# A change to a kernel

A Trainium2 kernel in Tile. Each change is traced through the code before it is run; then its result is given, and at the end why.

## The inputs

From the reference program:

~~~python
D_MODEL = 1024
BATCH = 1
SEQ = 128
DEPTH = 1
DEC_BATCH = 1
DEC_SEQ = 512
PAST_LEN = 128
F32 = jnp.float32
GRID_W = 64
DA_HEADS = 4
DA_HEAD_DIM = 64
DA_WIDTH = DA_HEADS * 2 * DA_HEAD_DIM
ROPE_PAIRS_PER_AXIS = DA_HEAD_DIM // 4
ROPE_BASE = 10000.0
Q_BLOCK = 128
RW_HEADS = 8
RW_HEAD_DIM = 64
RW_WIDTH = RW_HEADS * RW_HEAD_DIM
DECAY_LORA = 64
AAA_LORA = 64
GATE_LORA = 128
RW_COLS = 3 * RW_WIDTH + DECAY_LORA + AAA_LORA + GATE_LORA
RW_LNX_EPS = 64e-5
N_IN = 3 * DA_WIDTH + RW_COLS + 2 * D_MODEL
D_FF = 2816
CONV_W = 3
LN_EPS = 1e-5
ALPHA = (2.0 * DEPTH) ** 0.25
BETA = (8.0 * DEPTH) ** -0.25
kernel_name = 'hybrid_diffattn_birwkv7_prefix_dit_step'
_drawn_inputs = setup_inputs
def setup_inputs(seed: int = 0) -> dict:
    key = jax.random.key(seed)
    ks = iter(jax.random.split(key, 48))
    def nrm(shape, scale):
        return scale * jax.random.normal(next(ks), shape, F32)
    L = DEPTH
    D = D_MODEL
    return {
        'x_prompt': nrm((BATCH, SEQ, D), 1.0),
        'x_sample': nrm((DEC_BATCH, DEC_SEQ, D), 1.0),
        'cache_k': nrm((DEC_BATCH, L, PAST_LEN, DA_HEADS, 2, DA_HEAD_DIM), 1.0),
        'cache_v': nrm((DEC_BATCH, L, PAST_LEN, DA_HEADS, 2 * DA_HEAD_DIM), 1.0),
        'state_rwkv': nrm((DEC_BATCH, L, 2, RW_HEADS, RW_HEAD_DIM, RW_HEAD_DIM), 0.1),
        'c': nrm((DEC_BATCH, D), 1.0),
        'c_ctx': nrm((D,), 1.0),
        'w_ada': nrm((L, D, 6 * D), D ** -0.5),
        'b_ada': nrm((L, 6 * D), 0.02),
        'w_in': nrm((L, D, N_IN), D ** -0.5),
        'rw_mu': jax.random.uniform(next(ks), (L, 2, RW_COLS), F32, 0.0, 0.5),
        'rw_w0': nrm((L, 2, RW_WIDTH), 0.5),
        'rw_w_up': nrm((L, 2, DECAY_LORA, RW_WIDTH), 0.5 * DECAY_LORA ** -0.5),
        'rw_a0': nrm((L, 2, RW_WIDTH), 0.3),
        'rw_a_up': nrm((L, 2, AAA_LORA, RW_WIDTH), AAA_LORA ** -0.5),
        'rw_g_up': nrm((L, GATE_LORA, RW_WIDTH), GATE_LORA ** -0.5),
        'rw_k_k': 0.85 + nrm((L, RW_WIDTH), 0.05),
        'rw_k_a': 1.0 + nrm((L, RW_WIDTH), 0.05),
        'rw_r_k': nrm((L, RW_HEADS, RW_HEAD_DIM), 0.1),
        'rw_lnx_g': 1.0 + nrm((L, RW_WIDTH), 0.05),
        'rw_lnx_b': nrm((L, RW_WIDTH), 0.02),
        'da_lambda': nrm((L, 4, DA_HEAD_DIM), 0.1),
        'da_subln_g': 1.0 + nrm((L, 2 * DA_HEAD_DIM), 0.05),
        'w_o_attn': nrm((L, DA_WIDTH, D), DA_WIDTH ** -0.5),
        'w_o_rwkv': nrm((L, RW_WIDTH, D), RW_WIDTH ** -0.5),
        'w_out': nrm((L, D, D), BETA * D ** -0.5),
        'ln1_g': 1.0 + nrm((L, D), 0.05),
        'ln1_b': nrm((L, D), 0.02),
        'w_up': nrm((L, D, 2 * D_FF), D ** -0.5),
        'conv_w': nrm((L, CONV_W, D_FF), CONV_W ** -0.5),
        'conv_b': nrm((L, D_FF), 0.02),
        'w_down': nrm((L, D_FF, D), BETA * D_FF ** -0.5),
        'ln2_g': 1.0 + nrm((L, D), 0.05),
        'ln2_b': nrm((L, D), 0.02),
    }
def setup_inputs(seed=0):
    import zlib
    import numpy as np
    out = dict(_drawn_inputs(seed))
    spreads = {}
    factors = {'state_rwkv': 8.0,
     'rw_lnx_g': 8.0,
     'rw_lnx_b': 48.707,
     'da_lambda': 2.856,
     'da_subln_g': 8.0,
     'ln1_b': 2.996,
     'conv_b': 8.0,
     'ln2_b': 2.844}
    for name, (base, spread) in spreads.items():
        noise = np.random.default_rng([zlib.crc32(name.encode()), seed]).standard_normal(out[name].shape)
        drawn = base * np.exp(spread * noise) if base else spread * noise
        out[name] = __import__('jax').numpy.asarray(drawn.astype(out[name].dtype))
    for name, factor in factors.items():
        out[name] = (out[name] * factor).astype(out[name].dtype)
    return out
~~~

## The kernel

This version passes the check below. Parts that the changes do not touch are left out, as marked.

~~~python
import math
from contextlib import ExitStack
import numpy as np
import concourse.bass as bass
import concourse.tile as tile
from concourse import mybir
from concourse.masks import make_identity
from concourse._compat import with_exitstack
F32 = mybir.dt.float32
F32R = mybir.dt.float32r
AF = mybir.ActivationFunctionType
ALU = mybir.AluOpType
AX = mybir.AxisListType
PSUM = bass.MemoryType.PSUM
# ... lines 15 to 25 left out
NCH = 10
CH = 64
# ... lines 28 to 60 left out
def tile_layer(ctx, tc, x_prompt, x_sample, cache_k, cache_v, state_rwkv, c, c_ctx, w_ada, b_ada, w_in,
# ... lines 62 to 66 left out
    def chain(prev, bi):
        if prev is not None:
            tc.add_manual_dep(bi.ins, prev.ins.name,
# ... lines 70 to 74 left out
    psD = ctx.enter_context(tc.tile_pool(name="psD", bufs=2, space=PSUM))
# ... lines 76 to 79 left out
    vecs0 = [("cc", c_ctx, 8), ("c", c, 8), ("bsh", b_ada[0:D], 8), ("bsc", b_ada[D:2 * D], 8)]
# ... lines 81 to 100 left out
        ps = pool.tile([P, 512], F32, name="ps_v", **kw)
# ... lines 102 to 109 left out
    def ada_steps(c0, n, load, ps, small):
        prev = [None]
        wd = n // 4
        bank = [ps]
        def step(kb):
            wa = load(w_ada[kb * P:(kb + 1) * P, c0:c0 + n])
            if bank[0] is None:
                bank[0] = psD.tile([P, 512], F32, name="ps_d")
            elif callable(bank[0]):
                bank[0] = bank[0]()
            ps = bank[0]
            for j in range(4):
                prev[0] = chain(prev[0], nc.tensor.matmul(ps[32 * j:32 * j + 32, 0:wd], s32[:, kb, :], wa[:, j * wd:(j + 1) * wd],
                                start=kb == 0, stop=kb == KB - 1))
        def finish():
            bias, adas, ps = small("ada_b"), small("adas"), bank[0]
# ... lines 126 to 138 left out
        return [lambda kb=kb: step(kb) for kb in range(KB)] + [finish]
# ... lines 140 to 149 left out
    def load_w(src, kb, ncol=P, lo_eng=None, pin=lambda i: i):
        slabs = []
        for s0 in range(0, kb, SLAB):
# ... lines 153 to 157 left out
            nc.scalar.copy(out=wh, in_=ws)
            (lo_eng or nc.gpsimd).tensor_tensor(out=wl, in0=ws, in1=wh.bitcast(F32), op=ALU.subtract)
            slabs.append((s0, n, wh, wl))
        return slabs
    order = [False, None]
    def pq(bi):
        if order[0]:
            order[1] = chain(order[1], bi)
        return bi
    def dense(*args):
        for _ in dense_steps(*args):
            pass
    def dense_steps(slabs, kb, xh, xl, evac, extra=0, new=None):
        pss = [None, None]
        for s0, n, wh, wl in slabs:
            for hf in range(2):
                sl = slice(hf * (HALF + extra), extra + (hf + 1) * HALF)
# ... lines 175 to 177 left out
                for k in range(n):
                    g = s0 + k
                    for z, (w, x) in enumerate(((wh, xh), (wh, xl), (wl, xh))):
                        pq(nc.tensor.matmul(pd, w[:, k, :], x[:, g, sl], start=g == 0 and z == 0, stop=g == kb - 1 and z == 2))
                        if k < n - 1 or z < 2 or s0 + n < kb:
                            yield 1
                if s0 + n == kb:
                    evac(hf, pd)
                    yield 1
    def split(hi, lo, src, lo_eng=None):
        nc.scalar.copy(out=hi, in_=src)
# ... lines 189 to 202 left out
    def project_in(w, evac, scale=1.0, new=None):
        def ev(hf, pd):
            if hf == 0:
                ev.bs = const.tile([P, 2], F32, name="bs", tag="bs", bufs=2)
                nc.vector.tensor_scalar(out=ev.bs, in0=pd[:, 0:2], scalar1=scale, scalar2=None, op0=ALU.mult)
                evac(slice(0, TP), pd[:, 2:2 + TP], ev.bs[:, 0:1])
                evac(slice(TP, HALF), pd[:, 2 + TP:2 + HALF], ev.bs[:, 1:2])
            else:
                evac(slice(HALF, T), pd, ev.bs[:, 1:2])
        yield from dense_steps(w, KB, hh, hl, ev, 2, new)
    W_RW = 1536
    psR = mixin.enter_context(tc.tile_pool(name="psR", bufs=1, space=PSUM))
    def bank(pool, tag, bufs=1):
        return pool.tile([P, 512], F32, name="ps_" + tag, tag=tag, bufs=bufs)
# ... lines 217 to 222 left out
    scm = cb.tile([P, NCH, 65], mybir.dt.bfloat16, name="scm")
# ... lines 224 to 230 left out
    with tc.tile_pool(name="start", bufs=1) as sp, tc.tile_pool(name="psS", bufs=2, space=PSUM) as psS:
# ... lines 232 to 248 left out
        def ada1(ps, was, turned, dst, bias):
            n = len(was)
            prev = None
            for q, wa in enumerate(was):
                for k in range(4):
                    for j in range(4):
                        kb = 4 * (j // 2) + k
                        prev = chain(prev, pq(nc.tensor.matmul(ps[32 * j:32 * j + 32, q * P:(q + 1) * P], s32[:, kb, :],
                                     wa[:, kb, (j % 2) * P:(j % 2 + 1) * P], start=k == 0, stop=k == 3)))
            adas = sp.tile([P, n * P], F32, name="adas", tag=f"adas{n}", bufs=2 if n == 1 else 1)
            nc.scalar.copy(out=adas, in_=ps[:, 0:n * P])
            for q in range(n):
                pq(nc.tensor.transpose(out=turned[:, q * P:(q + 1) * P], in_=adas[:, q * P:(q + 1) * P], identity=ident))
# ... lines 262 to 266 left out
        def first_dense(b, pss, kbs):
            for hf in range(2):
                sl = slice(2 + hf * HALF, 2 + (hf + 1) * HALF)
                for kb in kbs:
                    for z, (w, x) in enumerate(((wfh, hh), (wfh, hl), (wfl, hh))):
                        pq(nc.tensor.matmul(pss[hf][:, 0:HALF], w[:, kb, b, :], x[:, kb, sl], start=kb == 0 and z == 0, stop=kb == KB - 1 and z == 2))
# ... lines 273 to 276 left out
        cv = vec("cc", 0, 16)
# ... lines 278 to 282 left out
        pss = [[psD.tile([P, 512], F32, name="ps_d") for _ in range(2)], [bank(psR, "m", 2) for _ in range(2)]]
        for q in range(4):
# ... lines 285 to 290 left out
            for k2 in range(2):
                kb = 2 * q + k2
                px, pe = bank(psR, "ch", 2), ps[:, (2 + k2) * P:(3 + k2) * P]
                for b in range(5):
                    pq(nc.tensor.transpose(out=px[:, b * P:(b + 1) * P] if b < 4 else pe, in_=xt[:, b, k2 * P:(k2 + 1) * P], identity=ident))
# ... lines 296 to 305 left out
        for b in range(2):
            nc.scalar.copy(out=raw[b][:, 1:129], in_=pss[b][0][:, 0:TP])
            nc.scalar.copy(out=raw[b][:, 131:323], in_=pss[b][0][:, TP:HALF])
            nc.scalar.copy(out=raw[b][:, 323:643], in_=pss[b][1][:, 0:HALF])
        ps, ps2 = (psS.tile([P, 512], F32, name="ps_ada", tag="ada") for _ in range(2))
# ... lines 311 to 315 left out
        ps = psS.tile([P, 512], F32, name="ps_ada", tag="ada")
        prev = None
        for n, (s, w) in enumerate(((shh, wfh), (shh, wfl), (shl, wfh))):
            for kb in range(KB):
                prev = chain(prev, pq(nc.tensor.matmul(ps[0:32, :], s[:, kb, :], w[:, kb].rearrange("p b n -> p (b n)"),
                                                    start=n == 0 and kb == 0, stop=n == 2 and kb == KB - 1)))
        nc.scalar.copy(out=shb[0:32, :], in_=ps[0:32, :])
        ps = psS.tile([P, 512], F32, name="ps_ada", tag="ada")
        for b in range(4):
            pq(nc.tensor.transpose(out=ps[:, b * 32:(b + 1) * 32], in_=shb[0:32, b * P:(b + 1) * P], identity=ident[0:32, 0:32]))
# ... lines 326 to 340 left out
        firsts = [[psD.tile([P, 512], F32, name="ps_d") for _ in range(2)], [bank(psR, "m", 2) for _ in range(2)]]
# ... lines 342 to 344 left out
    def token_shift(blk, out, pool, first=None, new=None):
# ... lines 346 to 350 left out
        if first is None:
            yield from project_in(load_w(w_in[:, W_RW + blk * P:W_RW + (blk + 1) * P], KB), evac, new=new)
        elif first > 1:
            ps = firsts[first - 2]
            for v, cols, src in ((0, slice(0, TP), ps[0][:, 0:TP]), (1, slice(TP, HALF), ps[0][:, TP:HALF]), (1, slice(HALF, T), ps[1][:, 0:HALF])):
# ... lines 356 to 368 left out
    def behind(n, f):
        later.append([n, f])
    def pull(n):
        for _ in range(n):
            if next(flow[0], None) is None:
                while later:
                    later.pop(0)[1]()
                return False
            for x in later:
                x[0] -= 1
            while later and later[0][0] <= 0:
                later.pop(0)[1]()
        return True
# ... lines 382 to 386 left out
    def need(i, key):
        while key not in R[i] and pull(1):
# ... lines 389 to 391 left out
    FB = 8
    rp = rwctx.enter_context(tc.tile_pool(name="rp", bufs=1, reuse_waits="tile"))
    def ft(name, w=T):
        return rp.tile([P, 650], F32, name=name, tag="f", bufs=FB)[:, 0:w]
    lwf = ft("lwf")
    for _ in token_shift(12, lwf, rp, 0):
        pass
    nc.scalar.activation(out=lwf[0:64, :], in_=lwf[0:64, :], func=AF.Tanh)
    for x, o in ((xw, 0), (xa, 64)):
        here, there = slice(o, o + 64), slice(64 - o, 128 - o)
        nc.scalar.copy(out=x[here, :], in_=lwf[here, :])
        nc.vector.tensor_copy(out=x[there, :], in_=x[here, :])
        nc.vector.tensor_tensor(out=lw[here, :], in0=lwf[here, :], in1=x[here, :].bitcast(F32), op=ALU.subtract)
    for _ in token_shift(13, sg, rp, 1):
# ... lines 406 to 408 left out
    R = [dict() for _ in range(4)]
    def rw_a(i):
        cs = slice(i * P, (i + 1) * P)
# ... lines 412 to 414 left out
        ups_ = rp.tile([P, 2, 2, P], F32R, name="ups", tag="ups", bufs=UPB)
        for z, o in ((0, 0), (1, 64)):
            here, there = slice(o, o + 64), slice(64 - o, 128 - o)
            nc.scalar.copy(out=ups_[here, z], in_=upw[here])
            nc.gpsimd.tensor_tensor(out=ups_[there, z], in0=upw[here], in1=ups_[here, z].bitcast(F32), op=ALU.subtract)
        gup = cb.tile([P, P], F32, name="gup", tag="gup", bufs=2)
        nc.sync.dma_start(out=gup, in_=rw_g_up[:, cs])
        st_in = cb.tile([64, 2, 2, 64], F32, name="st_in", tag="st_in", bufs=2)
        for d in range(2):
            nc.sync.dma_start(out=st_in[:, d], in_=state_rwkv[d, 2 * i:2 * i + 2].rearrange("h v k -> v h k"))
        r, kr = (rp.tile([P, T], F32, name=n_, tag="rk", bufs=2) for n_ in ("r", "kr"))
        v = rp.tile([P, T], F32, name="v", tag="v", bufs=2)
        R[i].update(r=r, kr=kr, v=v, upw=ups_, gup=gup, st_in=st_in)
        yield from token_shift(4 + i, kr, rp, 2 if i == 0 else None, None if i == 0 else newx())
        yield from token_shift(i, r, rp, 3 if i == 0 else None, None if i == 0 else newx())
        R[i].update(rk_in=1)
        yield from token_shift(8 + i, v, rp, None, newx())
        R[i].update(v_in=1)
    def rsqrt_heads(x, op, floor):
        ps = bank(psR, "m", 2)
        for b in range(5):
            pq(nc.tensor.matmul(ps[:, 2 * b:2 * b + 2], x[:, b * P:(b + 1) * P], bones[:, 0:P:64], start=True, stop=True))
        rn = rp.tile([P, 5, 2], F32, name="rn", tag="rn", bufs=2)
        nc.vector.tensor_scalar(out=rn, in0=ps[:, 0:10].rearrange("p (b e) -> p b e", e=2), scalar1=floor, scalar2=None, op0=op)
        for b0, b1 in RNB:
            nc.gpsimd.tensor_tensor(out=rn[:, b0:b1], in0=rn[:, b0:b1], in1=mhalf.unsqueeze(2).broadcast_to([P, b1 - b0, 2]), op=ALU.pow)
        return rn
    def spread(rn):
        rx = ft("rx").rearrange("p (b m) -> p b m", m=P)
        for b0, b1 in RNB:
            (nc.scalar.copy if RXA == 1 else nc.gpsimd.tensor_copy if RXA == 2 else nc.vector.tensor_copy)(
                out=rx[:, b0:b1].rearrange("p b (e m) -> p b e m", e=2), in_=rn[:, b0:b1].unsqueeze(3).broadcast_to([P, b1 - b0, 2, CH]))
        for hf in range(2):
            ps = bank(psR, "m", 2)
            for t0, n, b, o in ((0, 128, 0, 0), (128, 128, 1, 0), (256, 64, 2, 0), (0, 64, 2, 64), (64, 128, 3, 0), (192, 128, 4, 0))[3 * hf:3 * hf + 3]:
                pq(nc.tensor.matmul(ps[:, t0:t0 + n], rx[:, b, :], ident[:, o:o + n], start=True, stop=True))
            yield ps
    PE_ = [nc.vector if ch == "v" else nc.gpsimd for ch in PRE]
    def rw_b(i):
        r, kr, v, upw = (R[i][k] for k in ("r", "kr", "v", "upw"))
# ... lines 455 to 460 stand in the diff
        for hf, ps in enumerate(spread(rn)):
            sl = slice(hf * HALF, (hf + 1) * HALF)
            nc.vector.scalar_tensor_tensor(out=kk[:, sl], in0=kr[:, sl], scalar=vec("kk", i), in1=ps[:, 0:HALF], op0=ALU.mult, op1=ALU.mult)
            yield 1
        AR = [rp.tile([P, NCH, 2, CH], F32, name=f"AR{d}", tag=f"ar{d}", bufs=2) for d in range(2)]
        BK = [rp.tile([P, NCH, 2, CH], F32, name=f"BK{d}", tag="bk", bufs=2) for d in range(2)]
        gs = rp.tile([P, 2, 12], F32, name="gs", tag="gs", bufs=2)
        nc.gpsimd.memset(gs, 0.0)
        kfs = []
        r3, kk3 = (t.rearrange("p (c s) -> p c s", s=CH) for t in (r, kk))
        for d in range(2):
            ld = rp.tile([P, NCH, 65], F32, name="ld", tag="f", bufs=FB)
            ta = ft("ta")
            for hf in range(2):
                sl = slice(hf * HALF, (hf + 1) * HALF)
                ps = bank(psR, "m", 2)
                pq(nc.tensor.matmul(ps[:, 0:HALF], upw[:, 0, d, :], xw[:, sl], start=True, stop=False))
                pq(nc.tensor.matmul(ps[:, 0:HALF], upw[0:64, 0, d, :], lw[0:64, sl], start=False, stop=True))
                nc.scalar.activation(out=ld[:, 5 * hf:5 * hf + 5, 1:65], in_=ps[:, 0:HALF].rearrange("p (c s) -> p c s", s=CH), func=AF.Tanh, scale=0.5, bias=hw0[:, 4 * d + i:4 * d + i + 1])
                ps = bank(psR, "m", 2)
                pq(nc.tensor.matmul(ps[:, 0:HALF], upw[:, 1, d, :], xa[:, sl], start=True, stop=False))
                pq(nc.tensor.matmul(ps[:, 0:HALF], upw[64:128, 1, d, :], lw[64:128, sl], start=False, stop=True))
                nc.scalar.activation(out=ta[:, sl], in_=ps[:, 0:HALF], func=AF.Tanh, scale=0.5, bias=ha0[:, 4 * d + i:4 * d + i + 1])
                yield 1
            nc.gpsimd.memset(ld[:, :, 0:1], 0.0)
            nc.vector.tensor_scalar(out=ld[:, :, 1:65], in0=ld[:, :, 1:65],
                                    scalar1=-0.5 * EH, scalar2=-0.5 * EH, op0=ALU.mult, op1=ALU.add)
            yield 1
            E = ld
            nc.vector.tensor_tensor_scan(out=E.rearrange("p c s -> p (c s)"), data0=scm.rearrange("p c s -> p (c s)"),
                                         data1=ld.rearrange("p c s -> p (c s)"), initial=0.0, op0=ALU.mult, op1=ALU.add)
            yield 1
            mid, tot = E[:, :, 32], E[:, :, 64]
            tm = rp.tile([P, NCH], F32, name="tm", tag="tm", bufs=2)
            nc.vector.tensor_tensor(out=tm, in0=tot, in1=mid, op=ALU.subtract)
# ... lines 496 to 503 left out
            md = rp.tile([P, NCH], F32, name="md", tag="md", bufs=2)
            nc.vector.tensor_copy(out=md, in_=mid)
            Ec = E
            PE_[0].tensor_tensor(out=Ec, in0=E, in1=md.unsqueeze(2).broadcast_to([P, NCH, 65]), op=ALU.subtract)
            yield 1
            big = rp.tile([P, NCH, 65], F32, name="big", tag="f", bufs=FB)
            sgn = 1.0 if d == 0 else -1.0
            inc = slice(1, 65) if d == 0 else slice(0, 64)
            exc = slice(0, 64) if d == 0 else slice(1, 65)
# ... lines 513 to 515 left out
            yield 1
            rev = slice(None, None, 1 if d == 0 else -1)
            PE_[1].tensor_tensor(out=AR[d][:, :, 0, rev], in0=kk3, in1=big[:, :, exc], op=ALU.mult)
            PE_[2].tensor_tensor(out=AR[d][:, :, 1, :], in0=r3, in1=big[:, :, inc], op=ALU.mult)
            yield 1
            nb = BK[d][:, :, 0, rev]
            nc.vector.scalar_tensor_tensor(out=nb, in0=ta.rearrange("p (c s) -> p c s", s=CH), scalar=1.0, in1=kk3, op0=ALU.add, op1=ALU.mult)
            yield 1
            nc.vector.scalar_tensor_tensor(out=nb, in0=nb, scalar=-0.5, in1=inv, op0=ALU.mult, op1=ALU.mult)
            yield 1
            nc.vector.tensor_scalar(out=ta, in0=ta, scalar1=hka[:, i:i + 1], scalar2=hka1[:, i:i + 1], op0=ALU.mult, op1=ALU.add)
            kf = ta
            PE_[3].tensor_tensor(out=kf, in0=kr, in1=ta, op=ALU.mult)
            yield 1
            kfs.append(kf)
            nc.vector.tensor_tensor(out=BK[d][:, :, 1, rev], in0=kf.rearrange("p (c s) -> p c s", s=CH), in1=inv, op=ALU.mult)
            yield 1
        nc.scalar.activation(out=gs, in_=gs, func=AF.Exp)
        bon = kfs[0]
        PE_[4].tensor_tensor(out=bon, in0=kfs[0], in1=kfs[1], op=ALU.add)
        nc.vector.scalar_tensor_tensor(out=bon, in0=bon, scalar=vec("rk", i), in1=r, op0=ALU.mult, op1=ALU.mult)
        vrev = ft("vrev")
        nc.scalar.copy(out=vrev.rearrange("p (c s) -> p c s", s=CH), in_=v.rearrange("p (c s) -> p c s", s=CH)[:, :, ::-1])
        R[i].update(AR=AR, BK=BK, gs=gs, bon=bon, vrev=vrev)
        yield 1
    def rw_c(i):
        AR, BK, v, vrev = (R[i][k] for k in ("AR", "BK", "v", "vrev"))
        MS = rp.tile([P, 4 * NCH, P], F32, name="MS", tag="ms")
        for j in range(5):
            pss = [bank(psR, "m", 2), bank(psR, "ch", 2)]
            prev = None
            for q in range(4):
                d, cc = (4 * j + q) // NCH, (4 * j + q) % NCH
                for e in range(2):
                    hs = slice(64 * e, 64 * e + 64)
                    prev = chain(prev, pq(nc.tensor.matmul(pss[e][:, q * P:(q + 1) * P], BK[d][hs, cc, :, :], AR[d][hs, cc, :, :], start=True, stop=True)))
            pull(4)
            d0, d1 = 4 * j // NCH, (4 * j + 3) // NCH
            for e, ps in enumerate(pss):
                q0 = e * 20 + 4 * j
                if d0 == d1:
                    nc.vector.tensor_tensor(out=MS[:, q0:q0 + 4, :], in0=ps.rearrange("p (c s) -> p c s", s=P),
                                            in1=mk[:, d0:d0 + 1, :].broadcast_to([P, 4, P]), op=ALU.mult)
                else:
                    nc.vector.tensor_tensor(out=MS[:, q0:q0 + 4, :].rearrange("p (d c) s -> p d c s", d=2),
                                            in0=ps.rearrange("p (d c s) -> p d c s", d=2, s=P),
# ... lines 562 to 568 stand in the diff
            for p0, n in ((0, 4), (4, 1)):
                ps = bank(psR, "m", 2)
                for q in range(n):
                    pq(nc.tensor.transpose(out=ps[:, q * P:(q + 1) * P], in_=src[:, (p0 + q) * P:(p0 + q + 1) * P], identity=ident))
                for par in range(2):
                    nc.scalar.copy(
                        out=UV[64:128, :, d, 2 * p0 + par:2 * (p0 + n):2, :].rearrange("p e c s -> p c e s"),
                        in_=ps[64 * par:64 * par + 64, 0:n * P].rearrange("p (c e s) -> p c e s", e=2, s=CH))
                yield 1
        BT = rp.tile([P, 2 * NCH, P], F32, name="BT", tag="bt")
        R[i].update(BT=BT)
        for g in range(5):
            ps = bank(psR, "m", 2)
            for q in range(4):
                dc = g * 4 + q
# ... lines 584 to 600 stand in the diff
        X = rp.tile([104, 32, 32], F32, name="X", tag="st")
        tmp = rp.tile([104, 256], F32, name="tmpx", tag="tmpx")
        nc.gpsimd.memset(X[32:64], 0.0)
        prev = None
        for y in range(2):
            ps = bank(psR, "m", 2).rearrange("p (t s) -> p t s", s=32)
            for t in range(16):
# ... lines 608 to 616 stand in the diff
            n = 31 - j
            tv = tmp[:, 0:j * n].rearrange("p (t r) -> p t r", r=j)
            nc.vector.tensor_tensor(out=tv, in0=X[:, j:j + 1, 0:j].broadcast_to([104, n, j]),
# ... lines 620 to 626 stand in the diff
        for y in (1, 0):
            ps = bank(psR, "m", 2)
            for u in (3, 2, 1, 0):
                c0 = 128 * (4 * y + u)
                prev = chain(prev, pq(nc.tensor.transpose(out=ps[:, 104 * u:104 * u + 104], in_=Xf[:, c0:c0 + 128], identity=ident[0:104, 0:104])))
            for q in range(4):
                for b in range(2):
                    t0 = 32 * b + 16 * y + q
# ... lines 635 to 641 stand in the diff
        nc.vector.transpose(out=Y11, in_=MS[0:32, :, 0:32])
        pull(10)
        Vt = rp.tile([64, 40, 32], F32, name="Vt", tag="bk", bufs=2)
        ps = bank(psR, "m", 2)
        for ix in range(40):
            g, sl = ix % 4, ix // 4
            pq(nc.tensor.matmul(ps[32 * g:32 * g + 32, sl * 32:sl * 32 + 32], MS[0:32, ix, 32:64], Y11[:, ix, :], start=True, stop=True))
# ... lines 649 to 655 stand in the diff
            pq(nc.tensor.matmul(ps[32 * g:32 * g + 32, sl * 32:sl * 32 + 32], Vt[32:64, ix, :], MS[32:64, ix, 32:64], start=True, stop=True))
        for g in range(4):
            (nc.scalar.copy if g % 2 else nc.vector.tensor_copy)(
                out=MS[0:32, g::4, 32:64], in_=ps[32 * g:32 * g + 32, 0:320].rearrange("p (c s) -> p c s", s=32))
        ST = rp.tile([P, 2, NCH, CH], F32, name="ST", tag="st")
        ps = bank(psR, "m", 2)
        for d in range(2):
            pq(nc.tensor.transpose(out=ps[:, d * 64:d * 64 + 64], in_=st_in[:, d, :, :], identity=ident[0:64, 0:64]))
            nc.vector.tensor_scalar(out=ST[:, d, 2 if d == 0 else 9, :], in0=ps[:, d * 64:d * 64 + 64],
                                    scalar1=gs[:, d, 10:11], scalar2=None, op0=ALU.mult)
# ... lines 666 to 702 stand in the diff
                g = gs[:, d, cc:cc + 1]
                if not state:
                    nc.vector.tensor_scalar(out=dst, in0=src, scalar1=g, scalar2=None, op0=ALU.mult)
                else:
# ... lines 707 to 718 stand in the diff
            pq(nc.tensor.transpose(out=ps[0:64, d * P:(d + 1) * P], in_=FS[:, d, :], identity=ident))
        nc.scalar.copy(out=fo, in_=ps[0:64, 0:256].rearrange("p (d k) -> p d k", d=2))
        for d in range(2):
            nc.sync.dma_start(out=new_s[d, 2 * i:2 * i + 2].rearrange("e v k -> v e k"), in_=fo[:, d, :].rearrange("p (e k) -> p e k", e=2))
        R[i].update(UV=UV, ST=ST)
    def rw_e(i):
        AR, MS, UV, ST = (R[i][k] for k in ("AR", "MS", "UV", "ST"))
        y = ft("y")
        for c0, n in ((0, 2), (2, 8)):
            ps = bank(psR, "m", 2)
            vals = [(d, cc, 0) for cc in range(c0, c0 + n) for d in range(2)]
            states = [(d, cc, 1) for cc in range(c0, c0 + n) for d in range(2) if (d, cc) not in ((0, 0), (1, 1))]
            todo = vals + states
            prev = None
            for z, (d, cc, kind) in enumerate(todo):
                for e in range(2):
                    hs = slice(64 * e, 64 * e + 64)
                    w, x = (ST[hs, d, cc, :], AR[d][hs, cc, 1, :]) if kind else (UV[:, e, d, cc, :], MS[:, e * 20 + d * NCH + cc, 64:128])
                    prev = chain(prev, pq(nc.tensor.matmul(ps[hs, (cc - c0) * 64:(cc - c0) * 64 + 64], w, x, start=z == 0, stop=z == len(todo) - 1)))
            nc.scalar.copy(out=y[:, c0 * 64:(c0 + n) * 64], in_=ps[:, 0:n * 64])
        R[i].update(y=y)
    def rw_f(i):
        v, bon, gup, y = (R[i][k] for k in ("v", "bon", "gup", "y"))
        yc, sd = ft("yc"), ft("sd")
        for hf in range(2):
            sl = slice(hf * HALF, (hf + 1) * HALF)
            ps = bank(psR, "m", 2)
# ... lines 746 to 751 stand in the diff
            yield 1
        for hf, ps in enumerate(spread(rn)):
            sl = slice(hf * HALF, (hf + 1) * HALF)
            nc.vector.tensor_tensor(out=yc[:, sl], in0=yc[:, sl], in1=ps[:, 0:HALF], op=ALU.mult)
            yield 1
        for hf in range(2):
            sl = slice(hf * HALF, (hf + 1) * HALF)
            ps = bank(psR, "m", 2)
            pq(nc.tensor.matmul(ps[:, 0:HALF], bones, bon[:, sl], start=True, stop=True))
            nc.vector.tensor_tensor(out=v[:, sl], in0=ps[:, 0:HALF], in1=v[:, sl], op=ALU.mult)
            yield 1
        nc.vector.scalar_tensor_tensor(out=yc, in0=yc, scalar=vec("lxg", i), in1=v, op0=ALU.mult, op1=ALU.add)
        for hf in range(2):
            sl = slice(hf * HALF, (hf + 1) * HALF)
            ps = bank(psR, "m", 2)
            pq(nc.tensor.matmul(ps[:, 0:HALF], gup, sg[:, sl], start=True, stop=True))
            nc.vector.scalar_tensor_tensor(out=yc[:, sl], in0=yc[:, sl], scalar=vec("lxb", i), in1=ps[:, 0:HALF], op0=ALU.add, op1=ALU.mult)
            yield 1
        nc.sync.dma_start(out=yr_dram[i], in_=yc)
    fctx = ExitStack()
    OB = 4
    AQ = nc.scalar
    PQ = nc.sync
    fl = fctx.enter_context(tc.tile_pool(name="fill", bufs=1, side="right", reuse_waits="tile"))
    rope = fl.tile([P, 2, 72], F32, name="rope")
    nc.sync.dma_start(out=rope, in_=rope_t.rearrange("a p n -> p a n"))
    def turn(eng, x, a):
        x3 = x.rearrange("p (y x) -> p y x", x=64)
        eng.tensor_tensor(out=x3, in0=x3, in1=rope[:, a, 0:8].unsqueeze(2).broadcast_to([P, 8, 64]), op=ALU.mult)
        eng.tensor_tensor(out=x3, in0=x3, in1=rope[:, a, 8:72].unsqueeze(1).broadcast_to([P, 8, 64]), op=ALU.mult)
    def values(n4):
        vt = fl.tile([P, T], F32, name="vt", tag="o", bufs=OB)
        new = newx()
        def evac(cols, pd, bias):
            nc.scalar.activation(out=vt[:, cols], in_=pd, func=AF.Identity, bias=bias)
        def turned():
            vs = fl.tile([P, 5, P], F32, name="vs", tag="o", bufs=OB)
            for z0, nz in ((0, 4), (4, 1)):
                ps = new()
                for z in range(nz):
                    pq(nc.tensor.transpose(out=ps[:, z * P:(z + 1) * P], in_=vt[:, (z0 + z) * P:(z0 + z + 1) * P], identity=ident))
# ... lines 793 to 795 left out
        yield from project_in(load_w(w_in[:, 1024 + n4 * P:1024 + (n4 + 1) * P], KB), evac, new=new)
        behind(14, turned)
    def qk(h, col, out, scale, new):
# ... lines 799 to 801 left out
        yield from project_in(w, evac, scale, new)
# ... lines 803 to 808 left out
    def qk_head(h):
        def ot(name, dt=F32):
            return fl.tile([P, T], dt, name=name, tag="o", bufs=OB)
        for z, (col, scale) in enumerate(((h * P, 0.125), (512 + h * P, 1.0))):
# ... lines 813 to 816 left out
                ck = ot("ck")
                nc.sync.dma_start(out=ck[:, 0:P], in_=cache_k[:, h * P:(h + 1) * P])
            yield from qk(h, col, t_, scale, new)
            if z == 1:
                def turned(ck=ck, t_=t_, dst=dst, new=new):
                    ps = new()
                    pq(nc.tensor.transpose(out=ps[:, 0:P], in_=ck[:, 0:P], identity=ident))
                    pq(nc.tensor.transpose(out=ps[:, P:2 * P], in_=t_[:, 0:P], identity=ident))
                    nc.vector.tensor_copy(out=ck[:, P:3 * P], in_=ps[:, 0:2 * P])
                    AQ.dma_start(out=new_k[:, h * P:(h + 1) * P], in_=ck[:, 2 * P:3 * P])
                    co = ck.bitcast(F32R)
                    split(co[:, 3 * P:4 * P], co[:, 4 * P:5 * P], ck[:, P:2 * P], nc.gpsimd)
                    for y in range(2):
                        nc.sync.dma_start(out=dst[y, :, T:T + P], in_=ck[:, (3 + y) * P:(4 + y) * P])
                    stored(t_, dst)
                behind(14, turned)
            else:
                stored(t_, dst)
    def stored(t_, dst):
        hi = fl.tile([P, T], F32R, name="qkh", tag="o", bufs=OB)
        split(hi, t_.bitcast(F32R), t_, nc.gpsimd)
        AQ.dma_start(out=dst[0, :, 0:T], in_=hi.bitcast(F32))
        PQ.dma_start(out=dst[1, :, 0:T], in_=t_)
    g_dram = tc.dram_tile([2, KB, P, T], F32, name="g_dram")
    qk_dram = tc.dram_tile([2, 4, 2, P, T + P], F32, name="qk_dram")
    def gate(br, n):
        tg = fl.tile([P, T], F32, name="tg", tag="o", bufs=OB)
        col = 3328 + br * D + n * P
        def ev_g(cols, pd, bias):
            nc.scalar.activation(out=tg[:, cols], in_=pd, func=AF.Tanh, scale=0.5, bias=bias)
        yield from project_in(load_w(w_in[:, col:col + P], KB), ev_g, 0.5, newx())
        AQ.dma_start(out=g_dram[br, n], in_=tg)
    xctx = ExitStack()
    vals, heads_, gates = ([lambda z=z: values(z) for z in range(4)], [lambda z=z: qk_head(z) for z in range(4)],
                           [lambda z=z: gate(1 - z // 8, z % 8) for z in range(16)])
    pairs_ = [lambda i=i: rw_a(i) for i in range(4)]
# ... lines 853 to 858 stand in the diff
        if i:
            rw_e(i - 1)
        rw_c(i)
        need(i, "v_in")
        sides.append(rw_d(i))
        if i:
            sides.append(rw_f(i - 1))
        rw_i(i)
        if i < 3:
            need(i + 1, "rk_in")
            sides.append(rw_b(i + 1))
        rw_m(i)
        while sides:
            side()
            pull(3)
    rw_e(3)
    pull(12)
    for _ in rw_f(3):
        pull(8)
    while pull(1):
        pass
    order[0] = False
    xctx.close()
    rwctx.close()
    mixin.close()
    wctx = ExitStack()
    mosp = wctx.enter_context(tc.tile_pool(name="mosp", bufs=1, reuse_waits="tile"))
    actx = ExitStack()
    ap_ = actx.enter_context(tc.tile_pool(name="att", bufs=1, reuse_waits="tile"))
    psA = actx.enter_context(tc.tile_pool(name="psA", bufs=1, space=PSUM, reuse_waits="tile"))
    def abank(tag):
        return psA.tile([P, 512], F32, name=tag, tag=tag)
    lq = ap_.tile([1, 4, 64], F32, name="lq")
    nc.scalar.dma_start(out=lq, in_=da_lambda.rearrange("(o a) k -> o a k", o=1))
    lp = ap_.tile([1, 2, 64], F32, name="lp")
    nc.vector.tensor_tensor(out=lp, in0=lq[:, 0::2, :], in1=lq[:, 1::2, :], op=ALU.mult)
# ... lines 895 to 902 left out
    ps = abank("T")
# ... lines 904 to 906 left out
    def load_head(h):
        qs, kh, kl = [], [], []
        for m in range(2):
            rows = slice(64 * m, 64 * m + 64)
            for lst, nm, w, z, ys, nb in ((qs, "qs", T, 0, (0, 1), QSB), (kh, "ks", T + P, 1, (0, 0), 2 * QSB), (kl, "ks", T + P, 1, (1, 1), 2 * QSB)):
# ... lines 912 to 914 left out
                lst.append(t_)
# ... lines 916 to 921 left out
    def attend(head, t5):
# ... lines 923 to 927 left out
        for m in range(2):
# ... lines 929 to 937 left out
            pz.append(pt)
# ... lines 939 to 945 left out
        for z0 in range(0, nk_, 4):
# ... lines 947 to 950 left out
            nc.scalar.copy(out=aT[:, z0 * P:(z0 + nz) * P], in_=Tp[:, 0:nz * P])
        ps = T2[:, P:2 * P]
# ... lines 953 to 973 left out
    for h in range(4):
        heads.append(load_head(h))
# ... lines 976 to 991 left out
    def project(pool, br, xs, wo, n):
        tg = pool.tile([P, T], F32, name="tg", tag="tg", bufs=3)
        nc.sync.dma_start(out=tg, in_=g_dram[br, n])
        def ev_o(hf, pd):
            sl = slice(hf * HALF, (hf + 1) * HALF)
# ... lines 997 to 1015 left out
    with tc.tile_pool(name="yp", bufs=2, reuse_waits="tile") as yp:
# ... lines 1017 to 1031 left out
    def norm_stats(z, pool):
        st = pool.tile([P, 2, 6], F32, name="bst", tag="bst", bufs=2)
        for b in range(2):
            nc.vector.bn_stats(out=st[:, b, :], in_=z[:, b * 512:(b + 1) * 512])
        return norm_rest(st, pool)
    def norm_rest(st, pool):
        mv = pool.tile([P, 2], F32, name="bmv", tag="bmv", bufs=2)
        nc.vector.bn_aggr(out=mv, in_=st)
# ... lines 1040 to 1045 left out
    def mix_products(ps, t5, wo, k):
        a_h, a_l = mh[:, k, t5 * P:(t5 + 1) * P], ml[:, k, t5 * P:(t5 + 1) * P]
        for q, (lhs, w) in enumerate(((a_h, wo[0]), (a_h, wo[1]), (a_l, wo[0]))):
# ... lines 1049 to 1051 left out
    def load_up(j, pool):
# ... lines 1053 to 1058 left out
        for q in range(4):
# ... lines 1060 to 1062 left out
            ups.append(ws)
    with tc.tile_pool(name="p_out", bufs=1, reuse_waits="tile") as po:
# ... lines 1065 to 1073 left out
        zs = slice(0, 512)
# ... lines 1075 to 1085 left out
        for k in range(KB):
            (_, _, wh, wl), = load_w(w_out[k * P:(k + 1) * P, zs], 1, 512, nc.vector if k in KV else None, pin)
# ... lines 1088 to 1100 left out
        zs = slice(512, 1024)
        wo = []
        for k in range(KB):
# ... lines 1104 to 1107 left out
            wo.append((hi, lo))
        accs = five_banks()
        for t5 in range(5):
# ... lines 1111 to 1132 left out
            for q, (o, x0, x1) in enumerate(((t1, b12, hf[:, 0:4, 0:64]), (t2, b22, t1), (b12, b22, b12), (t4, t2, b21))):
                (nc.gpsimd if q in (TP_ if t5 < 4 else TPZ) else nc.vector).tensor_tensor(out=o, in0=x0, in1=x1, op=ALU.subtract)
            cols = slice(64 * t5, 64 * t5 + 64)
            for i, (q, n, src) in enumerate(((0, 2, hf.rearrange("p (y k) n -> p y k n", y=2)[:, :, :, 0:64]), (2, 1, b22.unsqueeze(1)),
# ... lines 1137 to 1141 left out
    with tc.tile_pool(name="mlp", bufs=2, reuse_waits="tile") as mp:
# ... lines 1143 to 1146 left out
        more, lnb = [], [None]
# ... lines 1148 to 1155 left out
            return mp.tile([P, 644], F32, name=name, tag="row", bufs=4)
# ... lines 1157 to 1159 left out
        def up_weights(j):
# ... lines 1161 to 1163 left out
            s1, s2, s3, s4 = (mp.tile([P, 4, P], F32, name="sums", tag="sums", bufs=SB) for _ in range(4))
            for q, (o, x0, x1, op) in enumerate(((s1, a21, a22, ALU.add), (s2, s1, a11, ALU.subtract),
# ... lines 1166 to 1168 left out
            for q, a in enumerate((a11, s2, a12, s1, s4, s3, a22)):
                wh, wl = ((more[0] if more and q in XQ else wpool).tile([P, 4, P], F32R, name=n_, tag=n_, bufs=XB if more and q in XQ else 3) for n_ in ("wh", "wl"))
                split(wh, wl, a, nc.vector if q in ULO else nc.gpsimd)
                ops.append((wh, wl))
            return ops
        def ffn_block(j):
# ... lines 1175 to 1180 left out
            def halves(h):
                return ((rt[:, 1 + 64 * h:65 + 64 * h], slice(0, 64)),
                        (rt[:, 131:643].rearrange("p (b n) -> p b n", n=P)[:, :, 64 * h:64 * h + 64], slice(64, HALF)))
            def product(q, b):
                wh, wl = ops[q]
                ps = (psF.tile([P, 512], F32, name="ps_e", tag="extra") if q in EX else psD.tile([P, 512], F32, name="ps_d"))[:, 0:HALF]
                for k in range(4):
                    for z, (w, x) in enumerate(((wh, oph), (wh, opl), (wl, oph))):
# ... lines 1189 to 1196 left out
            nc.scalar.copy(out=s1, in_=product(0, 0))
# ... lines 1198 to 1201 left out
            pq = product(5, 5)
            nc.vector.tensor_tensor(out=u3, in0=pq, in1=u2, op=ALU.add)
            gate_out(1, five(pq), five(s5), ALU.add)
# ... lines 1205 to 1216 left out
        def down_one(acc, t5, g, wh, wl, first, last):
# ... lines 1218 to 1220 left out
            nc.tensor.matmul(acc, a_l, wh, start=False, stop=last)
        def down(j, first, last, g, col, accs):
# ... lines 1223 to 1226 left out
            for t5 in range(5):
                down_one(accs[t5], t5, g, wh, wl, first, last)
# ... lines 1229 to 1232 left out
        def finish(t5, acc, st):
            z = zacc[:, t5, :]
            flush(acc, t5, 512, nc.vector)
            nc.vector.bn_stats(out=st[:, 1, :], in_=z[:, 512:1024])
            mv = norm_rest(st, mp)
            nm = mp.tile([P, 1], F32, name="nm", tag="nm", bufs=2)
            nc.vector.scalar_tensor_tensor(out=nm, in0=mv[:, 0:1], scalar=-1.0, in1=mv[:, 1:2], op0=ALU.mult, op1=ALU.mult)
            for y in range(2):
                zs = slice(512 * y, 512 * y + 512)
# ... lines 1242 to 1252 left out
        def block(j):
# ... lines 1254 to 1256 left out
            if j == 9:
                ln_ctx.close()
                more.append(ln_ctx.enter_context(tc.tile_pool(name="xp", bufs=1, reuse_waits="tile")))
        block(0)
        for j0, n in zip(starts, groups):
# ... lines 1262 to 1264 left out
            for j in js[1:]:
                block(j)
                pending.append(j)
# ... lines 1268 to 1285 left out
            ep = op_ctx.enter_context(tc.tile_pool(name="ep", bufs=1, side="right", reuse_waits="tile"))
# ... lines 1287 to 1290 left out
            for t5 in range(5):
                st = ep.tile([P, 2, 6], F32, name=f"st{t5}", bufs=1)
                nc.vector.bn_stats(out=st[:, 0, :], in_=zacc[:, t5, 0:512])
                sts.append(st)
# ... lines 1295 to 1297 left out
            for j, g in list(zip(js, gs_))[n - TJ:]:
# ... lines 1299 to 1302 left out
                ends.append((g, wh, wl))
            for t5 in range(5):
                for e, (g, wh, wl) in enumerate(ends):
# ... lines 1306 to 1310 left out
    row = np.repeat(np.arange(n // 64, dtype=np.float32), 64)
# ... lines 1312 to 1336 left out
def kernel(**inputs):
# ... lines 1338 to 1343 left out
    for name, a in given.items():
        arrays[f"in_{name}_dram"] = a
        args.append(nc.dram_tensor(f"in_{name}_dram", a.shape, mybir.dt.from_np(a.dtype), kind="ExternalInput").ap())
    for i, (shape, _) in enumerate(_OUTS):
        args.append(nc.dram_tensor(f"out_{i}_dram", shape, F32, kind="ExternalOutput").ap())
# ... lines 1349 to 1351 left out
    return tuple(r.results[0][f"out_{i}_dram"].reshape(s) for i, (_, s) in enumerate(_OUTS))
~~~

## The check

Each version is built for the chip and then run in the instruction-level simulator with its race detector on. The run must end, and the outputs must be finite and agree with the reference within bounds. A version can fail by a data race, a semaphore race, a deadlock, NaN or inf, wrong values, a read of memory that it has not written, or a refusal by the build. The simulator fills memory that was never written with NaN and refuses most reads of bytes that still belong to an earlier tile. Tile gives a tile its slot at its first write; tiles of one tag take their slots in the order in which the code first writes them, while other ready work may be reordered; a deadlock over slots is found when the kernel is built.

## Change 1, to the kernel above

~~~diff
--- before.py
+++ after.py
@@ -455,6 +455,7 @@
         kk = ft("kk")
         nc.scalar.activation(out=kk, in_=kr, func=AF.Square, scale=vec("kk", i))
         yield 1
+        yield 1
         rn = rsqrt_heads(kk, ALU.max, 1e-24)
         for _ in range(4):
             yield 1
@@ -562,7 +563,7 @@
                                             in1=mk.unsqueeze(2).broadcast_to([P, 2, 2, P]), op=ALU.mult)
         R[i].update(MS=MS)
     def rw_d(i):
-        BK, v, vrev, MS = (R[i][k] for k in ("BK", "v", "vrev", "MS"))
+        BK, v, vrev = (R[i][k] for k in ("BK", "v", "vrev"))
         UV = rp.tile([P, 2, 2, NCH, CH], F32, name="UV", tag="uv")
         R[i].update(UV=UV)
         for d, src in ((0, v), (1, vrev)):
@@ -584,17 +585,6 @@
                 pq(nc.tensor.transpose(out=ps[:, q * P:(q + 1) * P], in_=BK[dc // NCH][:, dc % NCH, :, :], identity=ident))
             nc.scalar.copy(out=BT[:, g * 4:g * 4 + 4, :], in_=ps.rearrange("p (c s) -> p c s", s=P))
             yield 1
-        UVf = UV.rearrange("p e d c s -> p e (d c) s")
-        for g in range(3):
-            n = 8 if g < 2 else 4
-            ps = bank(psR, "m", 2)
-            for q in range(n):
-                for e in range(2):
-                    pq(nc.tensor.matmul(ps[64 * e:64 * e + 64, q * 64:q * 64 + 64], MS[64:128, e * 20 + g * 8 + q, 0:64],
-                                        UVf[64:128, e, g * 8 + q, :], start=True, stop=True))
-            for e in range(2):
-                nc.scalar.copy(out=UVf[0:64, e, g * 8:g * 8 + n, :], in_=ps[64 * e:64 * e + 64, 0:n * 64].rearrange("p (k s) -> p k s", s=CH))
-            yield 1
         R[i].update(d_in=1)
     def rw_i(i):
         MS = R[i]["MS"]
@@ -608,9 +598,10 @@
                 for b in range(2):
                     rows = slice(32 * b, 32 * b + 32)
                     prev = chain(prev, pq(nc.tensor.matmul(ps[64 * b:64 * b + 40, t, :], MS[rows, :, 32 * b + 16 * y + t], ident[rows, rows], start=True, stop=True)))
+                if t % 8 == 7:
+                    pull(6)
             for b in range(2):
                 (nc.scalar.copy if b else nc.vector.tensor_copy)(out=X[64 * b:64 * b + 40, 16 * y:16 * y + 16, :], in_=ps[64 * b:64 * b + 40])
-        pull(8)
         Xf = X.rearrange("p t s -> p (t s)")
         nc.vector.memset(Xf[:, ::33], 1.0)
         for j in range(1, 31):
@@ -620,7 +611,7 @@
                                     in1=X[:, j + 1:32, j:j + 1].broadcast_to([104, n, j]), op=ALU.mult)
             nc.vector.tensor_tensor(out=X[:, j + 1:32, 0:j], in0=X[:, j + 1:32, 0:j], in1=tv, op=ALU.add)
             side()
-            pull(5)
+            pull(3)
         while "d_in" not in R[i]:
             side()
             pull(4)
@@ -635,7 +626,7 @@
                     (nc.scalar.copy if b else nc.vector.tensor_copy)(
                         out=MS[32 * b:32 * b + 32, :, t0:t0 + 13:4],
                         in_=ps[32 * q:32 * q + 32, 0:416].rearrange("p (u r) -> p r u", u=4)[:, 64 * b:64 * b + 40, :])
-        pull(10)
+        pull(24)
     def rw_m(i):
         AR, BT, UV, gs, st_in, MS = (R[i][k] for k in ("AR", "BT", "UV", "gs", "st_in", "MS"))
         Y11 = rp.tile([32, 40, 32], F32, name="Y11", tag="bk", bufs=2)
@@ -649,7 +640,7 @@
         for g in range(4):
             (nc.scalar.copy if g % 2 else nc.vector.tensor_copy)(
                 out=Vt[32:64, g::4, :], in_=ps[32 * g:32 * g + 32, 0:320].rearrange("p (c s) -> p c s", s=32))
-        pull(8)
+        pull(10)
         ps = bank(psR, "m", 2)
         for ix in range(40):
             g, sl = ix % 4, ix // 4
@@ -666,37 +657,42 @@
         pull(6)
         FS = rp.tile([P, 2, CH], F32, name="FS", tag="fs")
         UVf = UV.rearrange("p e d c s -> p e (d c) s")
-        def gap():
+        def gap(n):
             side()
-            pull(7)
-        def step(ins, rs, state, last):
+            pull(n)
+        def begin(ins, state):
             ps = bank(psR, "ch", 2)
+            for k, (d, cc) in enumerate(ins):
+                for e in range(2):
+                    ix = e * 20 + d * NCH + cc
+                    pq(nc.tensor.matmul(ps[64 * e:64 * e + 64, k * 64:k * 64 + 64], MS[64:128, ix, 0:64], UV[64:128, e, d, cc, :],
+                                        start=k == 0, stop=k == 1 and not state))
+            return ps
+        def step(ps, ins, rs, state, last, then):
             r1, pu, pst = (ps[:, 128 * q:128 * q + 128] for q in range(3))
             if state:
                 for k, (d, cc) in enumerate(ins):
                     for e in range(2):
                         pq(nc.tensor.matmul(r1[64 * e:64 * e + 64, k * 64:k * 64 + 64], AR[d][64 * e:64 * e + 64, cc, 0, :],
-                                         ST[64 * e:64 * e + 64, d, cc, :], start=True, stop=True))
-                R1 = rp.tile([64, 2, 2, CH], F32, name="R1", tag="r1", bufs=2)
-                for e in range(2):
-                    nc.vector.tensor_tensor(out=R1[:, e], in0=UVf[0:64, e, rs, :], op=ALU.add,
-                                            in1=r1[64 * e:64 * e + 64, :].rearrange("p (k s) -> p k s", s=CH))
-                gap()
+                                            ST[64 * e:64 * e + 64, d, cc, :], start=False, stop=k == 1))
+            R1 = rp.tile([64, 2, 2, CH], F32, name="R1", tag="r1", bufs=2)
+            for e in range(2):
+                (nc.scalar.copy if e else nc.vector.tensor_copy)(out=R1[:, e], in_=r1[64 * e:64 * e + 64, :].rearrange("p (k s) -> p k s", s=CH))
+            gap(8)
             for k, (d, cc) in enumerate(ins):
                 for e in range(2):
                     ix = e * 20 + d * NCH + cc
-                    pq(nc.tensor.matmul(pu[64 * e:64 * e + 64, k * 64:k * 64 + 64], MS[0:64, ix, 0:64],
-                                     R1[:, e, k, :] if state else UV[0:64, e, d, cc, :], start=True, stop=True))
+                    pq(nc.tensor.matmul(pu[64 * e:64 * e + 64, k * 64:k * 64 + 64], MS[0:64, ix, 0:64], R1[:, e, k, :], start=True, stop=True))
             for e in range(2):
                 (nc.scalar.copy if e else nc.vector.tensor_copy)(
                     out=UVf[0:64, e, rs, :], in_=pu[64 * e:64 * e + 64, :].rearrange("p (k s) -> p k s", s=CH))
-            gap()
             if last is None:
-                return
+                return None
+            gap(6)
             for k, (d, cc) in enumerate(ins):
                 for e in range(2):
                     pq(nc.tensor.matmul(pst[64 * e:64 * e + 64, k * 64:k * 64 + 64], BT[:, d * NCH + cc, 64 * e:64 * e + 64],
-                                     UV[:, e, d, cc, :], start=True, stop=True))
+                                        UV[:, e, d, cc, :], start=True, stop=True))
             for k, (d, cc) in enumerate(ins):
                 dst = FS[:, d, :] if last else ST[:, d, cc + 1 - 2 * d, :]
                 src = pst[:, k * 64:k * 64 + 64]
@@ -707,12 +703,18 @@
                     S0g = rp.tile([P, CH], F32, name="S0g", tag="s0g", bufs=3)
                     nc.scalar.activation(out=S0g, in_=ST[:, d, cc, :], func=AF.Copy, scale=g)
                     nc.vector.scalar_tensor_tensor(out=dst, in0=src, scalar=g, in1=S0g, op0=ALU.mult, op1=ALU.add)
-            gap()
+            nxt = begin(*then) if then else None
+            gap(8)
+            return nxt
         need(i, "v_in")
+        steps = []
         for s in range(8):
-            step([(0, 2 + s), (1, 9 - s)], slice(2 + s, 20 - s, 17 - 2 * s), True, None if s == 7 else False)
+            steps.append(([(0, 2 + s), (1, 9 - s)], slice(2 + s, 20 - s, 17 - 2 * s), True, None if s == 7 else False))
             if s < 2:
-                step([(0, s), (1, 1 - s)], slice(s, 12 - s, 11 - 2 * s), s == 1, s == 1)
+                steps.append(([(0, s), (1, 1 - s)], slice(s, 12 - s, 11 - 2 * s), s == 1, s == 1))
+        ps = begin(steps[0][0], steps[0][2])
+        for n, st in enumerate(steps):
+            ps = step(ps, *st, (steps[n + 1][0], steps[n + 1][2]) if n + 1 < len(steps) else None)
         ps = bank(psR, "m", 2)
         fo = rp.tile([64, 2, P], F32, name="fo", tag="tmpx")
         for d in range(2):
@@ -746,6 +748,8 @@
             pq(nc.tensor.matmul(ps[:, 0:HALF], cmat, y[:, sl], start=True, stop=True))
             nc.vector.tensor_copy(out=yc[:, sl], in_=ps[:, 0:HALF])
             nc.scalar.activation(out=sd[:, sl], in_=ps[:, 0:HALF], func=AF.Square, scale=0.125)
+            yield 1
+        for _ in range(2):
             yield 1
         rn = rsqrt_heads(sd, ALU.add, LNX_EPS)
         for _ in range(4):
@@ -853,6 +857,7 @@
     works = [pairs_[0]] + vals[0:3] + [pairs_[1], vals[3]] + heads_[0:2] + [pairs_[2]] + heads_[2:4] + gates[0:1] + [pairs_[3]] + gates[1:]
     flow[0] = (x for f in works for x in f())
     need(0, "rk_in")
+    pull(44)
     for _ in rw_b(0):
         pull(3)
     for i in range(4):
~~~

### Trace

1. The hunks, in order.
- `rw_b`: one more `yield 1` after the `Square`; no buffer.
- `rw_d` header: `MS` dropped from the unpack.
- `rw_d` tail: the block that wrote `UVf[0:64]` from `MS[64:128, ·, 0:64]` and `UVf[64:128]` is removed, with three "m" banks and three yields.
- `rw_i`: `pull(6)` moves inside the `t` loop, while an "m" bank is partly written; `pull(8)` goes.
- `pull(5)` becomes 3, `pull(10)` 24, `pull(8)` 10.
- `rw_m`: new `begin` takes a "ch" bank (bufs=2) and opens a group in columns 0:128; `step` adds the state matmuls with `start=False`, copies into `R1` (tag "r1") on two engines, and calls `begin` for the next step.
- `S0g` hunk: `nxt = begin(*then)`, `gap(8)`; the `steps` list and its driver loop.
- `rw_f`: two more yields.
- Main: `pull(44)` before `rw_b(0)`.

2. Does `begin` read the same values as the removed block? The old index was `e*20 + g*8 + q` with `g*8+q = d*NCH+cc`; the new one is `ix = e * 20 + d * NCH + cc`. The region is again `MS[64:128, ix, 0:64]`, but it is now read after `rw_i` and `rw_m` have modified `MS`. The printed writes there are `MS[32*b:32*b+32, ...]` for b = 0, 1 and `MS[0:32, g::4, 32:64]`, so rows 0:64 only. `UV[64:128]` is written only by the `rw_d` copies, which precede `d_in`, and `rw_i` loops `while "d_in" not in R[i]`. Both operands are written and unchanged.

3. Are the flags of `begin` sound? The four matmuls are (k=0,e=0), (0,1), (1,0), (1,1).
- k=0 sets start on partitions 0:64 and on 64:128, columns 0:64.
- The Trainium skill, "PSUM — Partial Sum Buffer", states that a first matmul clears the written-bits of the whole bank on the quadrants it writes, and that a matmul without the flag overwrites where the bit is clear.
- (0,0) clears quadrants 0 and 1, (0,1) clears 2 and 3, so neither clears the other.
- k=1 (columns 64:128, no start) finds clear bits and overwrites.
- The state matmuls, `start=False`, find set bits on all four blocks and add.

`pu` and `pst` use `start=True` in the same bank and clear these bits, but only after `R1` has been copied out. The sums come out as R1 = MS·V + AR·ST, provided the order holds.

4. What orders k=0 before k=1 in `begin`? The two write disjoint columns, so they share no bytes. Every one passes through `pq`, which chains while `order[0]` is true. The line that sets it true is left out; `order[0] = False` stands only after the last `pull`. The Trainium skill, "TensorE: Matmul & The Clock Gate", states that matmuls start and end in program order. This closes on the `pq` chain.

5. Do the new writes into one bank come from different row tiles?
- `begin`: both operands start at partition 64, K=64, row tile 64 for all four.
- State matmuls: e=0 uses `AR[d][0:64]`, `ST[0:64]`, row tile 0, into partitions 0:64; e=1 uses row tile 64.

So `r1[0:64]` is written by row tile 64 in `begin` and then by row tile 0 in `step`, in the same bank and quadrants 0 and 1. The PSUM page of the Trainium skill warns that two TensorE writes from different row tiles into one bank and quadrant collide when they overlap. In the old code, the change of row tile on a quadrant (partitions 64:128) had a read between the matmuls: `r1` to `R1` to `pu`. A chain edge gives queue order, which is not a completion wait. Step 6 looks for a wait between the two.

6. Middle and last trips.
- `begin` for step n+1 is issued after the `pst` matmuls of step n, in the other "ch" slot.
- Step order: main s=0, prompt s=0, main 1, prompt 1, main 2 … main 7.
- From main 2 on, the state matmul reads the `ST` block that the vector engine writes from the preceding `pst`, for example `ST[:, 0, 5]` for main 3 from `dst` of main 2. That wait shows the `pst` matmuls complete, and those were issued before `begin`. It says nothing of the `begin` matmuls issued after them.
- `gap(8)` traces pulled dense matmuls between the two, chained by `pq`. A semaphore that one of them posts is not awaited by the state matmul.

No line makes the state matmul wait for the end of `begin`.

7. First trip. `ps = begin(steps[0][0], steps[0][2])` is followed at once by `step`, with no `gap`. The PE sequence is: four matmuls of row tile 64 (ins (0,2) and (1,9)), then `AR[0][0:64, 2, 0]` × `ST[0:64, 0, 2]` on row tile 0 into `r1[0:64, 0:64]`. Its operands were written earlier: `AR` in `rw_b`, `ST[:, 0, 2]` by the `tensor_scalar` before `pull(6)`. Nothing new holds it back. The write (1,0) to `r1[0:64, 64:128]` is two instructions ahead, 64 columns wide, in the same bank and quadrants. The two writes are unordered beyond the queue, already for i=0.

8. `R1` copies: `nc.vector.tensor_copy` reads partitions 0:64 and `nc.scalar.copy` reads 64:128 of one bank, different quadrants, into `R1[:, e]` on partitions 0:64. Both engines may read PSUM. For the stateless step (prompt s=0) `stop` falls on k=1 of `begin` and `R1` is filled by the same copies. Legal and written.

9. Who writes `UVf[0:64]` now? The `pu` copies, with `rs` = slice(2,20,17) → 2, 19; at s=7 slice(9,13,3) → 9, 12; prompt 0, 11 and 1, 10. All twenty blocks per head are covered before `pst` or `rw_e` reads them, and the old add that read them first is gone.

10. "ch" slots: step n holds one, `begin` takes the other. With `last is None` only at main 7, the final step, the `None` return is unused. Slot n−1 is released by its `dst` readers, traced earlier. No cycle from these lines.

11. `pull(6)` at t=7 and t=15 advances only `flow`, not `side()`. The definition of `newx` is left out. The `X` matmuls are single start-and-stop writes of disjoint columns, so an interruption alters no sum. The changed pull counts, `pull(44)` and the yields shift when tags "rk", "v" and "o" are first written; those slot cycles cannot be formed from the printed lines.

12. Weighing. Values, flags and coverage close. A slot deadlock from retiming is possible but unshown. The unordered pair of step 7, row tile 64 then row tile 0 into one bank and quadrant, is present on every schedule at the first step of `rw_m(0)`. The forecast is a PSUM bank conflict reported as a data race.

Verdict before the run: it fails with a data race (chance of passing: 42 in 100).

### Result

The version failed with a data race.

~~~text
PsumBankConflict: PSUM bank conflict (core 0): PE WRITE(ps_ch_1802) and the earlier PE WRITE(ps_ch_1802) both use PSUM bank 5, partitions 0-31, and nothing orders them: the earlier instruction is PE instruction #990 and engine PE is only synchronized with PE instructions through #980. PSUM collision: two Tensor Engine matmuls from different row tiles (stationary operands at SBUF partitions 64 and 0, tiling mode 64x64) write the same PSUM bank quadrant (partitions 0-63 and 0-63) without ordering. The PE array runs different row tiles of one tiling mode concurrently; on trn2 this is NRT error 1004 (PSUM_COLLISION) at 4 or more fp32 columns per matmul and silently wrong sums at 1-2 columns.
Prior Instruction I-1805 :  PE Matmult out=[dt.float32@ps_ch_1802_set+64:[[512, 64], [1, 64]]] in=[dt.float32@UV_1333_set+165056:[[2560, 64], [1, 64]], dt.float32@MS_1120_set+330112:[[5120, 64], [1, 64]]] start_tensor_calc=False stop_tensor_calc=False tile_size=(64, 64) tile_position=(64, 0) 
Current Instruction I-1807 :  PE Matmult out=[dt.float32@ps_ch_1802_set:[[512, 64], [1, 64]]] in=[dt.float32@ST_1789_set+128:[[1280, 64], [1, 64]], dt.float32@AR0_926_set+256:[[1280, 64], [1, 64]]] start_tensor_calc=False stop_tensor_calc=False tile_size=(64, 64) tile_position=(0, 0) 
~~~

## Trying a fix

Step 7 found it: I-1805, earlier PE instruction #990, is `begin`'s row-tile-64 matmul; I-1807 is the state matmul on row tile 0. PE is synchronized only through #980. A read can separate them; `R1` can stage the first product.

~~~diff
--- before.py
+++ after.py
@@ -661,5 +661,5 @@
             side()
             pull(n)
-        def begin(ins, state):
+        def begin(ins):
             ps = bank(psR, "ch", 2)
             for k, (d, cc) in enumerate(ins):
@@ -667,7 +667,11 @@
                     ix = e * 20 + d * NCH + cc
                     pq(nc.tensor.matmul(ps[64 * e:64 * e + 64, k * 64:k * 64 + 64], MS[64:128, ix, 0:64], UV[64:128, e, d, cc, :],
-                                        start=k == 0, stop=k == 1 and not state))
-            return ps
-        def step(ps, ins, rs, state, last, then):
+                                        start=True, stop=True))
+            R1 = rp.tile([64, 2, 2, CH], F32, name="R1", tag="r1", bufs=2)
+            for e in range(2):
+                (nc.scalar.copy if e else nc.vector.tensor_copy)(out=R1[:, e], in_=ps[64 * e:64 * e + 64, 0:128].rearrange("p (k s) -> p k s", s=CH))
+            return ps, R1
+        def step(held, ins, rs, state, last, then):
+            ps, R1 = held
             r1, pu, pst = (ps[:, 128 * q:128 * q + 128] for q in range(3))
             if state:
@@ -675,8 +679,8 @@
                     for e in range(2):
                         pq(nc.tensor.matmul(r1[64 * e:64 * e + 64, k * 64:k * 64 + 64], AR[d][64 * e:64 * e + 64, cc, 0, :],
-                                            ST[64 * e:64 * e + 64, d, cc, :], start=False, stop=k == 1))
-            R1 = rp.tile([64, 2, 2, CH], F32, name="R1", tag="r1", bufs=2)
-            for e in range(2):
-                (nc.scalar.copy if e else nc.vector.tensor_copy)(out=R1[:, e], in_=r1[64 * e:64 * e + 64, :].rearrange("p (k s) -> p k s", s=CH))
+                                            ST[64 * e:64 * e + 64, d, cc, :], start=True, stop=True))
+                for e in range(2):
+                    nc.vector.tensor_tensor(out=R1[:, e], in0=R1[:, e], op=ALU.add,
+                                            in1=r1[64 * e:64 * e + 64, :].rearrange("p (k s) -> p k s", s=CH))
             gap(8)
             for k, (d, cc) in enumerate(ins):
@@ -704,5 +708,5 @@
                     nc.scalar.activation(out=S0g, in_=ST[:, d, cc, :], func=AF.Copy, scale=g)
                     nc.vector.scalar_tensor_tensor(out=dst, in0=src, scalar=g, in1=S0g, op0=ALU.mult, op1=ALU.add)
-            nxt = begin(*then) if then else None
+            nxt = begin(then) if then else None
             gap(8)
             return nxt
@@ -713,7 +717,7 @@
             if s < 2:
                 steps.append(([(0, s), (1, 1 - s)], slice(s, 12 - s, 11 - 2 * s), s == 1, s == 1))
-        ps = begin(steps[0][0], steps[0][2])
+        held = begin(steps[0][0])
         for n, st in enumerate(steps):
-            ps = step(ps, *st, (steps[n + 1][0], steps[n + 1][2]) if n + 1 < len(steps) else None)
+            held = step(held, *st, steps[n + 1][0] if n + 1 < len(steps) else None)
         ps = bank(psR, "m", 2)
         fo = rp.tile([64, 2, P], F32, name="fo", tag="tmpx")
~~~

Each `R1` copy waits for the `begin` matmuls on its partitions, and the state matmuls overwrite the columns it read, so they wait for the copy. The vector add restores MS·V + AR·ST. Two `R1` slots suffice: step n reads its tile for the last time at `pu`, before `begin` takes the next. No space is added. The retimed pulls and their slots in left-out lines remain the main risk; the race itself should be gone. Chance of passing: 85 in 100.

The patched version passed the check.

The pass confirms that the reported pair is gone: `R1` is filled from the bank before any state matmul writes it. It does not test the accumulation in PSUM, which the patch gives up: nine of the ten steps add on the vector engine again. The early `begin`, the removed block and every pull count stay. This cures the fault, because the state matmuls now wait for a read that itself waits for the `begin` matmuls. The patched version was not run on a chip.

## Why change 1 failed

The rule comes from the message and from the Trainium skill, "PSUM — Partial Sum Buffer": different row tiles must not write one bank and quadrant at once. A chip is harmed when they overlap: error 1004 at 4 or more columns, here 64. In the original kernel the `MS` product went to its own "m" bank and was copied into `UVf[0:64]`, so the state matmul had its quadrants of the "ch" bank without an unread product of another row tile in them.

The trace in hindsight. The forecast was right, and step 7 decided it. The printed code corrects two details that do not bear on the forecast. In step 6, main 2 reads the `ST` block written from the `pst` of main 1, because prompt 1 stands between and writes `FS`; the preceding `pst` feeds the state matmul only from main 3 on. In step 11, `pull` advances more than `flow`: it also runs the functions in `later` that have come due. Step 4 rested on the left-out line that sets `order[0]`, and step 11 on the left-out `newx`. The reported pair is that of the first step, so step 6's claim about later trips is not tested: the matmuls that `gap(8)` pulls come partly from left-out lines and may hold PE until `begin` has ended. The patched version changes the lines of `begin` and `step` for every trip. That version keeps every pull count and yield and passes, which settles the slot deadlock doubt of step 11 for it. It no longer uses the flags of step 3, so its pass says nothing of them.

To carry over. When a change lets two matmuls that use only part of the array's rows write one PSUM bank and quadrant, accumulating or not, compare the start partitions of their operands: different row tiles of one tiling mode writing there need a completion wait between them, and a queue-order chain is not one.
